# A change to a kernel

A Trainium2 kernel in raw Bass. Each change is traced through the code before it is run; then its result is given, and at the end why.

## The inputs

From the reference program:

~~~python
D_MODEL = 1024
BATCH = 1
SEQ = 512
DEPTH = 1
HEAD_DIM = 64
A_Q_HEADS = 6
A_KV_HEADS = 2
A_GROUPS = A_Q_HEADS // A_KV_HEADS
B_Q_HEADS = 6
B_KV_HEADS = 2
B_GROUPS = B_Q_HEADS // B_KV_HEADS
M_HEADS = 4
N_MEM = 256
GRID_W = 64
Q_BLOCK = 128
WINDOW = 128
ROPE_THETA = 10000.0
N_BRANCHES = 3
N_EXPERTS = 32
TOP_K = 4
D_EXPERT = D_MODEL
SWIGLU_ALPHA = 1.702
SWIGLU_LIMIT = 7.0
MOE_BLOCK = 128
EPS = 1e-6
A_Q = A_Q_HEADS * HEAD_DIM
A_KV = A_KV_HEADS * HEAD_DIM
B_Q = B_Q_HEADS * HEAD_DIM
B_KV = B_KV_HEADS * HEAD_DIM
M_Q = M_HEADS * HEAD_DIM
GATE_W = N_BRANCHES * D_MODEL
IN_WIDTH = A_Q + 2 * A_KV + B_Q + 2 * B_KV + M_Q + GATE_W
kernel_name = "hybrid_gated_gqa_window_memory_moe_encoder"
_drawn_inputs = setup_inputs
def setup_inputs(seed: int = 0) -> dict:
    key = jax.random.key(seed)
    ks = jax.random.split(key, 24)
    f32 = jnp.float32
    w = lambda k, shape, fan_in: jax.random.normal(k, shape, f32) * fan_in ** -0.5
    gain = lambda k, shape: 1.0 + 0.02 * jax.random.normal(k, shape, f32)
    small = lambda k, shape, sc: sc * jax.random.normal(k, shape, f32)
    L = DEPTH
    return {
        "x": jax.random.normal(ks[0], (BATCH, SEQ, D_MODEL), f32),
        "mem": jax.random.normal(ks[1], (BATCH, N_MEM, D_MODEL), f32),
        "norm_mix": gain(ks[2], (L, D_MODEL)),
        "w_in": w(ks[3], (L, D_MODEL, IN_WIDTH), D_MODEL),
        "q_norm_a": gain(ks[4], (L, HEAD_DIM)),
        "k_norm_a": gain(ks[5], (L, HEAD_DIM)),
        "sink_b": small(ks[6], (L, B_Q_HEADS), 0.5),
        "norm_mem": gain(ks[7], (L, D_MODEL)),
        "w_mem_kv": w(ks[8], (L, D_MODEL, 2 * M_Q), D_MODEL),
        "w_branch_a": w(ks[9], (L, A_Q, D_MODEL), A_Q),
        "w_branch_b": w(ks[10], (L, B_Q, D_MODEL), B_Q),
        "w_branch_m": w(ks[11], (L, M_Q, D_MODEL), M_Q),
        "w_out": w(ks[12], (L, D_MODEL, D_MODEL), D_MODEL),
        "norm_ffn": gain(ks[13], (L, D_MODEL)),
        "w_router": w(ks[14], (L, D_MODEL, N_EXPERTS), D_MODEL),
        "b_router": small(ks[15], (L, N_EXPERTS), 0.01),
        "w_gate_up": w(ks[16], (L, N_EXPERTS, D_MODEL, 2 * D_EXPERT), D_MODEL),
        "b_gate_up": small(ks[17], (L, N_EXPERTS, 2 * D_EXPERT), 0.02),
        "w_down": w(ks[18], (L, N_EXPERTS, D_EXPERT, D_MODEL), D_EXPERT),
        "b_down": small(ks[19], (L, N_EXPERTS, D_MODEL), 0.02),
        "norm_final": gain(ks[20], (D_MODEL,)),
    }
def setup_inputs(seed=0):
    import zlib
    import numpy as np
    out = dict(_drawn_inputs(seed))
    spreads = {}
    factors = {'norm_mix': 3.018,
     'q_norm_a': 6.422,
     'k_norm_a': 7.023,
     'sink_b': 61.576,
     'norm_mem': 5.471,
     'b_gate_up': 18.361,
     'b_down': 21.312,
     'norm_final': 8.678,
     'norm_ffn': 4.428,
     'b_router': 6.634}
    for name, (base, spread) in spreads.items():
        noise = np.random.default_rng([zlib.crc32(name.encode()), seed]).standard_normal(out[name].shape)
        drawn = base * np.exp(spread * noise) if base else spread * noise
        out[name] = __import__('jax').numpy.asarray(drawn.astype(out[name].dtype))
    for name, factor in factors.items():
        out[name] = (out[name] * factor).astype(out[name].dtype)
    return out
~~~

## The kernel

This version passes the check below. Parts that the changes do not touch are left out, as marked.

~~~python
from contextlib import ExitStack
import numpy as np
import concourse.bass as bass
from concourse import mybir
ALU = mybir.AluOpType
ACT = mybir.ActivationFunctionType
AX_X = mybir.AxisListType.X
F32 = mybir.dt.float32
F32R = mybir.dt.float32r
BF16 = mybir.dt.bfloat16
I32 = mybir.dt.int32
U32 = mybir.dt.uint32
P = 128
D = 1024
SEQ = 512
TB = SEQ // P
KD = D // P
N_MEM = 256
MB = N_MEM // P
HD = 64
# ... lines 21 to 31 left out
SLOTS = 96
QUARTER = 32
TRIOS = SLOTS // QUARTER
QCOLS = D // 4
MAX_JOBS = (SEQ * TOP_K + N_EXP * (SLOTS - 1)) // SLOTS + 1
MOST_BLOCKS = -(-SEQ // SLOTS)
MIN_PAIRS = SEQ * TOP_K // SLOTS // 2
# ... lines 39 to 47 left out
def constants():
# ... lines 49 to 64 left out
    cols[:, 5] = p // QUARTER
    cols[:, 6] = p
    cols[:, 7] = 1.0
    before = (p[:, None] < p[None, :]).astype(np.float32)
# ... lines 69 to 71 left out
    engine, depth = p // 8, 2 * (p % 4) + p % 8 // 4
# ... lines 73 to 85 left out
def encoder_kernel(nc, x, mem, norm_mix, w_in, q_norm_a, k_norm_a, sink_b, norm_mem, w_mem_kv,
# ... lines 87 to 89 left out
    with ctx:
        KIB = 1024
        base = -(-nc.sbuf_base // 32) * 32
        ctx.enter_context(nc.sbuf_tensor("whole_sbuf", [P, (nc.sbuf_usable_end - base - 64) // 4], F32))
        def sb(name, shape, dt, at):
            return nc.alloc_sbuf_tensor_at(name, shape, dt, offset=base + at)
# ... lines 96 to 159 left out
        bias_sb = sb("bias_sb", [P, 2, QCOLS], F32, 204 * KIB)
# ... lines 161 to 170 left out
        before = small("before", [P, P], F32)
# ... lines 172 to 179 left out
        one_hot = small("one_hot", [P, TB, N_EXP, TOP_K], F32)
        place_hot = sb("place_hot", [P, TB, N_EXP, TOP_K], F32, 112 * KIB)
        chosen = small("chosen", [P, TB, N_EXP], F32)
        chosen_sum = small("chosen_sum", [P, TB + 1, N_EXP], F32)
        count_gt = small("count_gt", [P, MOST_BLOCKS, N_EXP], F32)
        blocks = small("blocks", [P, N_EXP], F32)
        blocks_end = small("blocks_end", [P, N_EXP], F32)
        blocks_start = small("blocks_start", [P, N_EXP], F32)
        job_ge = small("job_ge", [N_EXP, NJ], F32)
        job_lt = small("job_lt", [N_EXP, NJ], F32)
        job_hot = small("job_hot", [N_EXP, NJ], F32)
        place = small("place", [P, TB, N_EXP], F32)
        dest = small("dest", [P, CHOICES], F32)
        dest_job = small("dest_job", [P, CHOICES], I32)
        dest_jobf = small("dest_jobf", [P, CHOICES], F32)
        dest_slot = small("dest_slot", [P, CHOICES], F32)
        dest_vals = small("dest_vals", [P, CHOICES, 2], F32)
        rank_0 = small("rank_0", [P, TB], F32)
        chosen_0 = small("chosen_0", [P, TB], F32)
        taken_0 = small("taken_0", [P, TB], F32)
        left_at = at
        x2_left = small("x2_left", [P, KD // 2, P], F32)
        slot_hot_0 = sb("slot_hot_0", [P, TB, P], F32, left_at)
        assert at <= 128 * KIB
        slot_hot = sb("slot_hot", [P, CHOICES, P], F32, 172 * KIB)
        job_vals = sb("job_vals", [P, CHOICES, 2, NJ], F32, 180 * KIB)
        job_hots = sb("job_hots", [P, CHOICES, NJ], F32, 187 * KIB)
        gate_e = sb("gate_e", [P, TB, N_EXP], F32, 190 * KIB + 512)
        GU_AT = (96, 104, 64, 72, 80, 88, 32, 40, 48, 56, 128, 136, 144, 152, 112, 120)
        DN_AT = (0, 8, 16, 24)
        gu_pair = [sb(f"gu_pair{i}", [P, 4 * D], F32, at * KIB) for i, at in enumerate(GU_AT[0::2])]
        dn_pair = [sb(f"dn_pair{i}", [P, 4 * D], F32, at * KIB) for i, at in enumerate(DN_AT[0::2])]
        gu_w = [gu_pair[i // 2][:, (i % 2) * 2 * D:(i % 2 + 1) * 2 * D] for i in range(16)]
        dn_w = [dn_pair[i // 2][:, (i % 2) * 2 * D:(i % 2 + 1) * 2 * D] for i in range(4)]
        xt = sb("xt", [P, TRIOS, KD, QUARTER], F32, 160 * KIB)
        slot_table = sb("slot_table", [P, 2, NJ], F32, 164 * KIB)
        sum_rows = sb("sum_rows", [P, NJ, TRIOS], I32, 164 * KIB + 448)
        slot_gates = sb("slot_gates", [P, NJ, TRIOS], F32, 164 * KIB + 1120)
# ... lines 218 to 223 stand in the diff
        same_slot = sb("same_slot", [P, TRIOS, P], F32, 196 * KIB)
        slot_of = sb("slot_of", [P, 2, P], F32, 201 * KIB)
        y_sb = sb("y_sb", [P, TRIOS, QCOLS], F32, 188 * KIB)
        at = 192 * KIB
        job_table = small("job_table", [1, 2, 64], I32)
        mark_sb = small("mark_sb", [1, 1], F32)
        mark_act = small("mark_act", [1, 1], F32)
        sg_mark = small("sg_mark", [1, 1], F32)
        y_gate = small("y_gate", [P, 2, TRIOS], F32)
        last_row = small("last_row", [P, TB, TRIOS], F32)
        table_end = small("table_end", [1, 1], F32)
        limits = small("limits", [P, 3], F32)
        slot_rows = small("slot_rows", [P, NJ], I32)
        no_rows = small("no_rows", [P, TRIOS], I32)
        gather_row_0 = small("gather_row_0", [P, 1], I32)
        gather_row = small("gather_row", [P, 2, TRIOS], I32)
        sum_row = small("sum_row", [P, 2, TRIOS], I32)
        row_miss = small("row_miss", [P, NJ], F32)
        row_miss_0 = small("row_miss_0", [P, 1], F32)
        assert at <= 196 * KIB
        xf = sb("xf", [P, TB, D], F32, 96 * KIB)
        final_gain = sb("final_gain", [P, D], F32, 202 * KIB)
        final_stat = sb("final_stat", [P, 3, TB], F32, 206 * KIB + 1824)
        f_ss, f_rt, f_rstd = (final_stat[:, n, :] for n in range(3))
        down_bias = sb("down_bias", [P, D], F32, 160 * KIB)
        y_hi_last = sb("y_hi_last", [P, TRIOS, QCOLS], F32R, 170 * KIB)
        y_lo_last = sb("y_lo_last", [P, TRIOS, QCOLS], F32R, 184 * KIB)
        token_hot = sb("token_hot", [P, TRIOS, TB, P], F32R, 177 * KIB)
        xf_squares = sb("xf_squares", [P, D], F32, 0)
        LOGITS_BANK = (4, 5, 6, 3)
        ps = ctx.enter_context(nc.psum_tensor("ps", [P, 8, 512], F32))
        h2_rows = nc.dram_tensor("h2_rows", (SEQ + SLOTS, D), F32).ap()
        x_rows = nc.dram_tensor("x_rows", (SEQ + SLOTS, D), F32).ap()
        x_left_in = [sem(f"x_left_in{t}") for t in range(TB)]
        x_right_in = [sem(f"x_right_in{t}") for t in range(TB)]
        mem_in = sem("mem_in")
        const_in = sem("const_in")
# ... lines 261 to 290 left out
        gemm_ps = sem("gemm_ps")
# ... lines 292 to 357 left out
        down_bias_in = sem("down_bias_in")
        y_hi_ready = sem("y_hi_ready")
        y_lo_ready = sem("y_lo_ready")
# ... lines 361 to 364 left out
        xf_ready = sem("xf_ready")
# ... lines 366 to 369 left out
        act_ready = sem("act_ready")
        act_t_done = sem("act_t_done")
        y_ready = sem("y_ready")
# ... lines 373 to 418 left out
        def split_high(act, u, parts=(0, 1)):
            if u >= 2:
                act.wait_ge(gemm_ps, GEMMS[u - 1])
            for n in parts:
                a, b = halves(u)[n]
                act.wait_ge(*((first_in, 16) if u == a == 0 else (raw_in[u % 2], RAW_BASE[u])))
                nc.scalar.activation(wh[u % 2][:, a * COLS:b * COLS], raw[u % 2][:, a * COLS:b * COLS],
                                     ACT.Copy).then_inc(wh_done, 1)
# ... lines 427 to 444 left out
        ITEM_STEP = {n: s for s, n in ITEM_AT.items()}
# ... lines 446 to 450 left out
        DN_PARTS = KD // 2
        GU_PAIRS = KD // 2
        DN_PAIRS = DN_PARTS // 2
        PARTS = KD + DN_PARTS
# ... lines 455 to 461 left out
        def _(sp):
# ... lines 463 to 507 left out
            sp.dma_start(h2_rows[SEQ:SEQ + SLOTS, :], x[0, 0:SLOTS, :]).then_inc(rows_out, 16)
# ... lines 509 to 547 left out
            for t in range(TB):
                sp.dma_start(xf[:, t, :], x_rows[t * P:(t + 1) * P, :]).then_inc(xf_in[t], 16)
            for t in range(TB - 1):
                sp.wait_ge(out_ready, t + 1)
                sp.dma_start(out[0, t * P:(t + 1) * P, :], xf[:, t, :]).then_inc(out_done, 16)
            for n in range(2):
                sp.wait_ge(out_ready, TB + n)
                sp.dma_start(out[0, SEQ - P:SEQ, n * COLS:(n + 1) * COLS], xf[:, TB - 1, n * COLS:(n + 1) * COLS]).then_inc(out_done, 16)
            sp.wait_ge(out_done, 16 * (TB + 1))
        @block.scalar
        def _(act):
# ... lines 559 to 587 left out
            def take_proj(u, pieces, row=0):
                for t in range(UNIT_TB[u]):
# ... lines 590 to 592 left out
                    for dst, a, b in pieces(t):
# ... lines 594 to 597 left out
                        ins = nc.scalar.activation(dst, src, ACT.Copy, scale=row_rstd[:, row + t:row + t + 1])
# ... lines 599 to 607 left out
            def take_item(n):
                kind, _, slot = ITEMS[n]
                bank = 4 + n % 2 if n < 4 else 6 + (ITEM_STEP[n] // TB + 1) % 2
                act.wait_ge(qk_ps, n + 1)
                nc.scalar.activation(k_t[:] if kind == "k" else q_t[:, slot, :], ps[:, bank, :], ACT.Copy).then_inc(qk_done, 1)
# ... lines 613 to 624 left out
            def take_probs_t(s):
# ... lines 626 to 629 left out
                for g in range(2):
                    act.wait_ge(pt_ps, 2 * s + g + 1)
                    nc.scalar.activation(probs_t[:, s % 2, g, lo:hi, :], ps[:, 4 + g, 0:(hi - lo) * P].rearrange("p (c q) -> p c q", q=P),
                                         ACT.Copy).then_inc(pt_done, 1)
            def take_y(n):
                act.wait_ge(y_ps, TB * (n + 1))
                nc.scalar.activation(y_t[:, TWO_HEADS[n][2], :], ps[:, 6 + n % 2, :], ACT.Copy).then_inc(y_done, 1)
# ... lines 637 to 656 left out
            nc.scalar.activation(y_hi[:], y_t[:], ACT.Copy).then_inc(y_hi_done, 1)
            def take_merged(ks):
                for k in ks:
                    act.wait_ge(mt_ps, k + 1)
                    nc.scalar.activation(h_hi[:, k, :], ps[:, k, :], ACT.Copy).then_inc(m_hi_done, 1)
# ... lines 662 to 673 left out
            def keep_bias(e):
                nc.scalar.activation(bias_now[:], bias_all[:, e, :, :].rearrange("p e h c -> p e (h c)"), ACT.Copy).then_inc(bias_kept, 1)
# ... lines 676 to 688 left out
            def take_x2(t):
# ... lines 690 to 692 left out
                nc.scalar.activation(x2_t[:, 4:8, :], ps[:, 1, :].rearrange("p (k m) -> p k m", k=4),
                                     ACT.Copy).then_inc(x2t_a, 1)
# ... lines 695 to 706 left out
            def take_xt(j):
                act.wait_ge(x_ps, j + 1)
                nc.scalar.activation(xt[:].rearrange("p g k t -> p k g t"),
                                     ps[:, 6:8, :].rearrange("p h n -> p (h n)").rearrange("p (k t g) -> p k g t", k=KD, g=4)[:, :, 0:TRIOS, :],
                                     ACT.Copy).then_inc(xt_done, 1)
            def sigmoid(j):
                nc.scalar.activation(sg_sb[:], ps[:, 0:TRIOS, 0:QCOLS], ACT.Relu, bias=limits[:, 0:1], scale=-1.0).then_inc(under_limit, 1)
                act.wait_ge(under_limit, j + 1)
                nc.scalar.activation(sg_sb[:], sg_sb[:], ACT.Sigmoid, bias=limits[:, 1:2], scale=-ALPHA).then_inc(sg_ready, 1)
            def seed(j):
# ... lines 717 to 720 left out
                nc.scalar.activation(ps[:, 0:TRIOS, :], bias_sb[:].rearrange("p (a h) n -> p a (h n)", a=1).to_broadcast([P, TRIOS, COLS]),
                                     ACT.Copy).then_inc(seeded, 1)
            def keep_gate(j, b):
                nc.scalar.activation(y_gate[:, b:b + 1, :], slot_gates[:, bass.ds(j, 1), :], ACT.Copy).then_inc(gate_kept, 1)
            act.wait_ge(cleared, 1)
            seed(0)
            act.wait_ge(limits_ready, 1)
            take_xt(0)
            act.wait_ge(table_ready, 1)
            e = act.value_load(job_table[0:1, 0, 1:2], min_val=0, max_val=N_EXP - 1)
            keep_bias(bass.ds(e, 1))
            act.wait_ge(gate_t_ps, 1)
            nc.scalar.activation(gate_t[:].rearrange("p t n -> p (t n)"), ps[:, 4, :], ACT.Copy).then_inc(gate_t_ready, 1)
            nc.scalar.activation(sg_mark[:], ones[0:1, 0:1], ACT.Sigmoid)
            wait_part(act, 0, KD - 1)
            sigmoid(0)
            take_xt(1)
            seed(1)
            act.wait_ge(sum_rows_ready, 1)
            pairs_but_one = act.value_load(job_table[0:1, 1, 1:2], min_val=MIN_PAIRS - 1, max_val=NJ // 2 - 1)
            with act.Fori(0, pairs_but_one) as i:
                for b in range(2):
                    j = i * 2 + b
                    act.wait_ge(y_ready, j + 1)
                    keep_gate(j, b)
                    act.wait_ge(bias_turned, j + 2)
                    e = act.value_load(job_table[0:1, 0, bass.ds(j + 2, 1)], min_val=0, max_val=N_EXP - 1)
                    keep_bias(bass.ds(e, 1))
                    act.wait_ge(act_ready, j + 1)
                    wait_part(act, i, stream(b, KD - 1))
                    sigmoid(j + 1)
                    seed(j + 2)
            keep_gate(pairs_but_one * 2, 0)
            act.wait_ge(act_ready, pairs_but_one * 2 + 1)
            wait_part(act, pairs_but_one, stream(0, KD - 1))
            sigmoid(pairs_but_one * 2 + 1)
            act.wait_ge(y_ready, pairs_but_one * 2 + 1)
            keep_gate(pairs_but_one * 2 + 1, 1)
            nc.scalar.activation(mark_act[:], ones[0:1, 0:1], ACT.Sqrt).then_inc(last_gate_kept, 1)
            act.wait_ge(last_gate_kept, 1)
# ... lines 761 to 767 stand in the diff
                    act.wait_ge(xf_ready, t + 1)
# ... lines 769 to 775 stand in the diff
                nc.scalar.activation(f_rt[:, t:t + 1], f_ss[:, t:t + 1], ACT.Sqrt, bias=limits[:, 2:3], scale=1.0 / D).then_inc(frt_ready, 1)
        @block.gpsimd
        def _(pool):
            step = Tally(pool, pool_chain)
            pool.dma_start(band[:, 0:2, :], fixed[:, 3 * P + 8:5 * P + 8].rearrange("p (a n) -> p a n", a=2)).then_inc(band_in, 16)
            pool.dma_start(ident_b[:], fixed[:, 0:P]).then_inc(band_in, 16)
            nc.gpsimd.memset(ones[:], 1.0)
            nc.gpsimd.memset(band[:, 2, :], MASKED).then_inc(ones_ready, 1)
            def mark(n):
                pool.wait_ge(marked, n)
                nc.gpsimd.tensor_tensor(mark_sb[:], ones[0:1, 0:1], ones[0:1, 0:1], ALU.mult).then_inc(marked, 1)
            def keep_gather_row(s, j):
                nc.gpsimd.tensor_tensor(gather_row[:, s:s + 1, :], sum_rows[:, bass.ds(j, 1), :], no_rows[:].rearrange("p (a g) -> p a g", a=1),
                                        ALU.add).then_inc(rows_kept, 1)
            def keep_sum_row(s, j):
                nc.gpsimd.tensor_tensor(sum_row[:, s:s + 1, :], sum_rows[:, bass.ds(j, 1), :], no_rows[:].rearrange("p (a g) -> p a g", a=1),
                                        ALU.add).then_inc(rows_kept, 1)
            def gather(s, rows):
                nc.gpsimd.indirect_dma_start(out=xg[s][:], out_offset=None, in_=h2_rows,
                                             in_offset=bass.IndirectOffsetOnAxis(ap=rows, axis=0),
                                             bounds_check=SEQ - 1, oob_is_err=False).then_inc(xg_in[s], 16)
            def gather_quarters(s):
                for g in range(TRIOS):
                    nc.gpsimd.indirect_dma_start(out=xq[s][:, g, :], out_offset=None, in_=h2_rows.rearrange("r (q n) -> (r q) n", q=4),
                                                 in_offset=bass.IndirectOffsetOnAxis(ap=gather_row[:, s, g:g + 1], axis=0),
                                                 bounds_check=4 * SEQ - 1, oob_is_err=False).then_inc(xg_in[s], 16)
            def add_rows(s):
                for g in range(TRIOS):
                    nc.gpsimd.indirect_dma_start(out=x_rows.rearrange("r (q n) -> (r q) n", q=4),
                                                 out_offset=bass.IndirectOffsetOnAxis(ap=sum_row[:, s, g:g + 1], axis=0),
                                                 in_=y_sb[:, g, :], in_offset=None, bounds_check=4 * SEQ - 1, oob_is_err=False,
                                                 compute_op=ALU.add).then_inc(added, 16)
            pool.dma_start(x_rows[SEQ:SEQ + SLOTS, :], x[0, 0:SLOTS, :]).then_inc(added, 16)
            pool.wait_ge(h2_done, TB)
            nc.gpsimd.memset(limits[:, 0:1], LIMIT)
            nc.gpsimd.memset(limits[:, 1:2], LIMIT_SIG)
            nc.gpsimd.memset(limits[:, 2:3], EPS).then_inc(limits_ready, 1)
            nc.gpsimd.memset(no_rows[:], 0).then_inc(marked, 1)
# ... lines 814 to 831 left out
            def scatter(j, b):
                pool.wait_ge(y_ready, j + 2)
# ... lines 834 to 858 left out
        def _(dve):
# ... lines 860 to 871 left out
            nc.vector.tensor_scalar(row_ms[:, 0:6], row_ss[:, 0:6], 1.0 / D, EPS, ALU.mult, ALU.add).then_inc(ms_ready, 1)
# ... lines 873 to 885 left out
            step.link(nc.vector.tensor_reduce(head_ss[:], squares[:].rearrange("p t (h d) -> p (t h) d", d=HD), AX_X, ALU.add))
            nc.vector.tensor_scalar(head_ss[:], head_ss[:], 1.0 / HD, EPS, ALU.mult, ALU.add).then_inc(ms_ready, 1)
# ... lines 888 to 897 left out
            def rotate(t, c0, table, by_cos, by_sin, groups):
# ... lines 899 to 908 left out
                total = nc.vector.tensor_tensor(v, by_cos[:], by_sin[:], ALU.add)
# ... lines 910 to 920 left out
            def maxima(s):
# ... lines 922 to 928 left out
                if kind == "b":
                    dve.wait_ge(max_ready, s + 1)
                    nc.vector.tensor_tensor(sink_arg[:, s % 2, :], neg_max[:, s % 2, :], of_pair(sinks, j), ALU.add).then_inc(arg_ready, 1)
            def normalise(s):
# ... lines 933 to 935 left out
                if kind == "b":
                    dve.wait_ge(sink_done, s - FIRST_B + 1)
                    step.link(nc.vector.tensor_tensor(total, total, sink_exp[:, s % 2, :], ALU.add))
# ... lines 939 to 961 left out
            for i in range(6):
# ... lines 963 to 968 left out
                for t in range(TB):
# ... lines 970 to 980 left out
                    nc.vector.tensor_tensor(m, m, gated[:, t % 2, :], ALU.add).then_inc(merge_done, 1)
# ... lines 982 to 985 left out
            def add_x(n, t):
                dve.wait_ge(gemm_ps, GEMMS[16 + n] + t + 1)
                v = x2[:, t, n * COLS:(n + 1) * COLS]
                nc.vector.tensor_tensor(v, v, ps[:, 4 * n + t, :], ALU.add).then_inc(x2_done, 1)
            def norm_h2(t):
                dve.wait_ge(sq2_done, t + 1)
                nc.vector.tensor_scalar(row_ms[:, t:t + 1], row_ss[:, t:t + 1], 1.0 / D, EPS, ALU.mult, ALU.add).then_inc(ms2_ready, 1)
# ... lines 993 to 1005 left out
            def take_top(t):
                dve.wait_ge(lg_ps, t + 1)
                bank = LOGITS_BANK[t]
                step.link(nc.vector.scalar_tensor_tensor(out=logits[:, t, :], in0=ps[:, bank, 0:N_EXP], scalar=row_rstd[:, t:t + 1], in1=router_b[:],
                                                         op0=ALU.mult, op1=ALU.add))
# ... lines 1011 to 1014 left out
                else:
                    step.link(ins)
                    step.inc(nc.vector.tensor_tensor(taken_0[:, t + 1:t + 2], taken_0[:, t:t + 1], chosen_0[:, t:t + 1], ALU.add))
# ... lines 1018 to 1023 left out
            def choose(t):
                step.link(nc.vector.tensor_tensor(one_hot[:, t, :, :], experts,
                                                  top_if[:, t:t + 1, 0:TOP_K].to_broadcast([P, N_EXP, TOP_K]), ALU.is_equal))
                step.link(nc.vector.tensor_reduce(chosen[:, t, :], one_hot[:, t, :, :], AX_X, ALU.add))
                ins = nc.vector.tensor_tensor(chosen_sum[:, t + 1, :], chosen_sum[:, t, :], chosen[:, t, :], ALU.add)
# ... lines 1029 to 1039 left out
            step.inc(nc.vector.tensor_scalar(dest_vals[:, :, 0].rearrange("p (t k) -> p t k", t=TB),
                                             cols[:, 0:TB].rearrange("p (t a) -> p t a", a=1).to_broadcast([P, TB, TOP_K]), 1.0, None, ALU.add))
            def turn_bias(j):
                dve.wait_ge(bias_kept, j + 1)
                nc.vector.transpose(bias_sb[:].rearrange("p h (i c) -> p h c i", c=8),
                                    bias_now[:].rearrange("p a (h c) -> p h c a", h=2).to_broadcast([P, 2, 8, QUARTER])).then_inc(bias_turned, 1)
# ... lines 1046 to 1059 left out
            step.link(nc.vector.scalar_tensor_tensor(out=rank_0[:], in0=ps[:, 7, 0:TB], scalar=1.0, in1=chosen_0[:], op0=ALU.add, op1=ALU.mult))
# ... lines 1061 to 1065 left out
            nc.vector.scalar_tensor_tensor(out=gather_row_0[:, 0:1], in0=row_miss_0[:], scalar=-1.0, in1=ps[:, 2, 0:1],
                                           op0=ALU.add, op1=ALU.add).then_inc(row_0_ready, 1)
            dve.wait_ge(place_ps, 1)
            for m in range(MOST_BLOCKS):
                step.inc(nc.vector.tensor_scalar(count_gt[:, m, :], ps[:, 0, P:P + N_EXP], float(SLOTS * m), None, ALU.is_gt))
            dve.wait_ge(dve_chain, step.n)
            step.link(nc.vector.tensor_reduce(blocks[:], count_gt[:].rearrange("p m e -> p e m"), AX_X, ALU.add))
            step.link(nc.vector.tensor_scalar(blocks[:, 0:1], blocks[:, 0:1], 1.0, None, ALU.max))
            step.link(nc.vector.tensor_tensor_scan(blocks_end[:], ones[:, 0:N_EXP], blocks[:], 0.0, ALU.mult, ALU.add))
            nc.vector.tensor_tensor(blocks_start[:], blocks_end[:], blocks[:], ALU.subtract).then_inc(blocks_ready, 1)
            step.inc(nc.vector.tensor_scalar(job_table[0:1, 1, 1:2], blocks_end[0:1, N_EXP - 1:N_EXP], 0.5, -0.75, ALU.mult, ALU.add))
            dve.wait_ge(blocks_ready, 1)
            step.link(nc.vector.scalar_tensor_tensor(out=place[:], in0=blocks_start[:].rearrange("p (a e) -> p a e", a=1).to_broadcast([P, TB, N_EXP]), scalar=float(SLOTS),
                                                     in1=ps[:, 0, 0:P].rearrange("p (t e) -> p t e", t=TB), op0=ALU.mult, op1=ALU.add))
# ... lines 1080 to 1090 left out
            for t in range(TB):
                step.inc(nc.vector.tensor_reduce(dest[:, t * TOP_K:(t + 1) * TOP_K], place_hot[:, t, :, :].rearrange("p e k -> p k e"), AX_X, ALU.add))
            dve.wait_ge(dve_chain, step.n)
            step.link(nc.vector.tensor_scalar(dest_job[:], dest[:], 1.0 / SLOTS, 0.5 / SLOTS - 0.5, ALU.mult, ALU.add))
            step.link(nc.vector.tensor_copy(dest_jobf[:], dest_job[:]))
            step.inc(nc.vector.scalar_tensor_tensor(out=dest_slot[:], in0=dest_jobf[:], scalar=-float(SLOTS), in1=dest[:],
                                                    op0=ALU.mult, op1=ALU.add))
# ... lines 1098 to 1101 left out
            def number_hots():
# ... lines 1103 to 1110 left out
                nc.vector.tensor_reduce(gate_e[:], place_hot[:], AX_X, ALU.add).then_inc(gate_e_ready, 1)
            def take_slots():
# ... lines 1113 to 1115 left out
                nc.vector.scalar_tensor_tensor(out=slot_rows[:], in0=row_miss[:], scalar=-1.0, in1=ps[:, 5, 0:NJ],
                                               op0=ALU.add, op1=ALU.add).then_inc(slots_ready, 1)
                nc.vector.scalar_tensor_tensor(out=slot_table[:, 0, :], in0=row_miss[:], scalar=-1.0, in1=ps[:, 5, 0:NJ],
                                               op0=ALU.add, op1=ALU.add).then_inc(slot_table_ready, 1)
            def take_sum_rows():
# ... lines 1121 to 1123 left out
                nc.vector.tensor_scalar(sum_rows[:], parts[:, 0, :, :], 4.0, cols[:, 5:6], ALU.mult, ALU.add).then_inc(sum_rows_ready, 1)
            def turn_act(j):
                dve.wait_ge(act_ready, j + 1)
                nc.vector.transpose(act_t[:], act_sb[:]).then_inc(act_t_done, 1)
# ... lines 1128 to 1130 left out
            def clamp(j):
                dve.wait_ge(under_limit, j + 1)
                nc.vector.tensor_scalar(lin_sb[:], ps[:, 0:TRIOS, QCOLS:2 * QCOLS], LIMIT, -LIMIT, ALU.min, ALU.max).then_inc(l_ready, 1)
            def activate(j):
                dve.wait_ge(sg_ready, j + 1)
                nc.vector.scalar_tensor_tensor(out=sg_sb[:], in0=ps[:, 0:TRIOS, 0:QCOLS], scalar=LIMIT, in1=sg_sb[:],
                                               op0=ALU.min, op1=ALU.mult).then_inc(gs_ready, 1)
                dve.wait_ge(l_ready, j + 1)
                dve.wait_ge(gs_ready, j + 1)
                nc.vector.scalar_tensor_tensor(out=act_sb[:].rearrange("p (c x) -> p x c", c=KD), in0=lin_sb[:].rearrange("p g (i c) -> p (g i) c", c=KD),
                                               scalar=1.0, in1=sg_sb[:].rearrange("p g (i c) -> p (g i) c", c=KD),
                                               op0=ALU.add, op1=ALU.mult).then_inc(act_ready, 1)
            def take_y(j, b):
                dve.wait_ge(gate_kept, j + 1)
                dve.wait_ge(added, j * (16 * TRIOS) + 16)
                nc.vector.tensor_tensor(y_sb[:], ps[:, 3:3 + TRIOS, 0:QCOLS], y_gate[:, b, :].rearrange("p (g a) -> p g a", a=1).to_broadcast([P, TRIOS, QCOLS]),
                                        ALU.mult).then_inc(y_ready, 1)
            number_hots()
            nc.vector.tensor_copy(same_slot[:].rearrange("p g (q t) -> p g q t", q=4),
                                  ident[:].rearrange("p (t g q) -> p g q t", g=4, q=1)[:, 0:TRIOS, :, :].to_broadcast([P, TRIOS, 4, QUARTER])).then_inc(same_slot_ready, 1)
            dve.wait_ge(limits_ready, 1)
            nc.vector.memset(table_end[:], 0.0).then_inc(y_ready, 1)
            take_slots()
            dve.wait_ge(seeded, 1)
            turn_bias(1)
            wait_part(dve, 0, KD - 1)
            clamp(0)
            activate(0)
            turn_act(0)
            take_sum_rows()
            pairs_but_one = dve.value_load(job_table[0:1, 1, 1:2], min_val=MIN_PAIRS - 1, max_val=NJ // 2 - 1)
            with dve.Fori(0, pairs_but_one) as i:
                for b in range(2):
                    j = i * 2 + b
                    dve.wait_ge(seeded, j + 2)
                    turn_bias(j + 2)
                    wait_part(dve, i, stream(b, KD - 1))
                    dve.wait_ge(act_t_done, j + 1)
                    clamp(j + 1)
                    activate(j + 1)
                    turn_quarters(b, i)
                    wait_part(dve, i, stream(b, PARTS - 1))
                    take_y(j, b)
                    turn_act(j + 1)
            wait_part(dve, pairs_but_one, stream(0, KD - 1))
            dve.wait_ge(act_t_done, pairs_but_one * 2 + 1)
# ... lines 1177 to 1182 stand in the diff
            dve.wait_ge(last_row_ready, TB)
            for t in range(TB):
                for g in range(TRIOS):
# ... lines 1186 to 1205 stand in the diff
            def norm(t):
                inverse(t)
                nc.vector.scalar_tensor_tensor(out=xf[:, t, :], in0=xf[:, t, :], scalar=f_rstd[:, t:t + 1], in1=final_gain[:],
                                               op0=ALU.mult, op1=ALU.mult).then_inc(out_ready, 1)
            for t in range(TB - 1):
                add_last(t)
            for t in range(TB - 1):
                norm(t)
# ... lines 1214 to 1220 stand in the diff
        def _(pe):
            def three(bank, hi, lo, w_hi, w_lo, start, stop):
                nc.tensor.matmul(bank, hi, w_hi, start=start, stop=False)
                nc.tensor.matmul(bank, hi, w_lo, start=False, stop=False)
                return nc.tensor.matmul(bank, lo, w_hi, start=False, stop=stop)
            def gemm(u, hi, lo, free, ks=None, ready=None, between=None):
                n_k = UNIT_K[u]
                ks = ks or range(n_k)
                mid = halves(u)[0][1]
                h_w, l_w = kview(wh[u % 2], n_k, COLS), kview(wl[u % 2], n_k, COLS)
                for t in range(UNIT_TB[u]):
                    free(t)
                    for k in ks:
                        if t == 0 and ready:
                            ready(k)
                        if t == 0 and k in (0, mid):
                            pe.wait_ge(wl_done, 2 * u + (2 if k else 1))
                        if between:
                            between(t, k)
                        m = slice(t * P, (t + 1) * P)
                        last = three(ps[:, BANK[u] + t, :], hi[:, k, m], lo[:, k, m], h_w[:, k, :], l_w[:, k, :], k == 0, k == n_k - 1)
                    if ks[-1] == n_k - 1:
                        last.then_inc(gemm_ps, 1)
            def turn(bank, col, src):
                n = src.shape[0]
                return nc.tensor.transpose(ps[0:src.shape[1], bank, col:col + n], src, ident[0:n, 0:n])
            pe.wait_ge(ident_in, 16)
            pe.wait_ge(gains_in, 48)
            turn(0, 0, gain_rows[:]).then_inc(tr_ps_gain, 1)
            pe.wait_ge(gains_ready, 1)
            def warm_up(bank, n):
                for _ in range(n):
                    nc.tensor.matmul(ps[:, bank, 3 * P:4 * P], ones[:], ones[:], start=True, stop=True)
            pe.wait_ge(ones_ready, 1)
            warm_up(7, 8)
            def turn_x(ks, arrived):
                for t in range(TB):
                    pe.wait_ge(arrived[t], 16)
# ... lines 1259 to 1277 left out
            def item(n):
                kind, c0, _ = ITEMS[n]
                if n < 4:
                    bank = 4 + n % 2
                    if n >= 2:
                        pe.wait_ge(qk_done, n - 1)
                else:
                    at_pair = ITEM_STEP[n] // TB
                    bank = 6 + (at_pair + 1) % 2
# ... lines 1287 to 1293 left out
                for c in range(TB):
                    src = kv_mem[:, c % 2, (c // 2) * P:(c // 2 + 1) * P] if kind == "m" else proj[:, c, c0:c0 + P]
                    last = turn(bank, c * P, src)
                last.then_inc(qk_ps, 1)
            def scores(s):
# ... lines 1299 to 1309 left out
                for g in range(2):
                    rows, bank = slice(HD * g, HD * (g + 1)), 2 * (s % 2) + g
                    q_b = q_t[rows, slot, qb * P:(qb + 1) * P]
                    if kind == "b":
                        lo, hi, off = window(qb)
                        last = nc.tensor.matmul(ps[:, bank, off * P:(off + hi - lo) * P], q_b, k_t[rows, lo * P:hi * P],
                                                start=True, stop=False, skip_group_check=True)
                    else:
                        keys = q_t[rows, 5, (slot - GROUPS) * N_MEM:(slot - GROUPS + 1) * N_MEM] if kind == "m" else k_t[rows, :]
                        last = nc.tensor.matmul(ps[:, bank, 0:WIDTH[kind]], q_b, keys, start=True, stop=True)
                if kind == "b":
                    for g in range(2):
                        bank = 2 * (s % 2) + g
                        nc.tensor.matmul(ps[:, bank, 0:P], ident_b[:], band[:, 0 if qb else 2, :],
                                         start=False, stop=False, skip_group_check=True)
                        last = nc.tensor.matmul(ps[:, bank, 2 * P:3 * P], ident_b[:], band[:, 1 if qb < TB - 1 else 2, :],
# ... lines 1326 to 1339 left out
            def times_v(s):
# ... lines 1341 to 1356 left out
                for c in range(lo, hi):
                    for g in range(2):
                        rows = slice(HD * g, HD * (g + 1))
                        last = nc.tensor.matmul(ps[rows, 6 + n % 2, qb * P:(qb + 1) * P], v[c][:, rows], probs_t[:, s % 2, g, c, :],
# ... lines 1361 to 1372 left out
            gemm(3, mem_hi, mem_lo, lambda t: None, between=first_scores)
# ... lines 1374 to 1382 left out
            def turn_merged(ks, free):
                if ks[0]:
                    pe.wait_ge(merge_done, 4 * TB)
                for k in ks:
                    free(k)
# ... lines 1388 to 1458 left out
            gemm(17, h_hi, h_lo, lambda t: None, between=router_between)
# ... lines 1460 to 1475 left out
                             skip_group_check=True)
            nc.tensor.matmul(ps[:, 0, 0:P], before[:], chosen[:].rearrange("p t e -> p (t e)"), start=False, stop=True,
                             skip_group_check=True).then_inc(place_ps, 1)
            stay_awake(6)
            pe.wait_ge(blocks_ready, 1)
            turn(1, 0, blocks_end[:])
            turn(1, P, blocks_start[:]).then_inc(blocks_ps, 1)
            stay_awake(3)
            pe.wait_ge(hot_ready, 1)
            nc.tensor.matmul(ps[0:1, 3, 0:NJ], cols[0:N_EXP, 6:7], job_hot[:], start=True, stop=True).then_inc(hot_ps, 1)
            for g in range(TRIOS):
                last = nc.tensor.matmul(ps[:, g, :], ident_b[:], ident_b[:].rearrange("p (a n) -> p a n", a=1).to_broadcast([P, 4, P]),
                                        start=True, stop=True)
            last.then_inc(cleared, 1)
            stay_awake(2)
            def slot_tables(k):
                if k == 2:
                    pe.wait_ge(vals_ready, 1)
                    for c in range(CHOICES):
                        last = nc.tensor.matmul(ps[:, 5, 0:2 * NJ], slot_hot[:, c, :], job_vals[:, c, :, :].rearrange("p v j -> p (v j)"),
                                                start=c == 0, stop=c == CHOICES - 1)
                    last.then_inc(slots_ps, 1)
                    pe.wait_ge(gate_e_ready, 1)
                    for t in range(TB):
                        for q in range(4):
                            last = nc.tensor.matmul(ps[QUARTER * q:QUARTER * (q + 1), 4, t * P:(t + 1) * P], gate_e[:, t, :], ident[:], start=True, stop=True, skip_group_check=True)
                    last.then_inc(gate_t_ps, 1)
            def turn_tokens(s):
                for k in range(KD):
                    last = turn(6 + k // 4, (k % 4) * P, xg[s][:].rearrange("s (p k) -> s k p", k=KD)[:, k, :])
                last.then_inc(x_ps, 1)
            def spread_slots():
                pe.wait_ge(slot_table_ready, 1)
                pe.wait_ge(same_slot_ready, 1)
                for g in range(TRIOS):
                    last = nc.tensor.matmul(ps[:, 3, g * 2 * NJ:(g + 1) * 2 * NJ], same_slot[:, g, :], slot_table[:].rearrange("p v j -> p (v j)"),
                                            start=True, stop=True, skip_group_check=True)
# ... lines 1513 to 1520 stand in the diff
                for k in range(KD):
                    w = gu_w[s * KD + k]
                    if k % 2 == 0:
                        pe.wait_ge(gu_in[s * GU_PAIRS + k // 2], loads * 16)
                    for g in range(TRIOS):
                        for q in range(4):
                            last = nc.tensor.matmul(ps[quarter(q), g, :], xt[:, g, k, :],
                                                    w.rearrange("p (h n) -> p h n", h=2)[:, :, q * QCOLS:(q + 1) * QCOLS],
# ... lines 1529 to 1536 stand in the diff
                        pe.wait_ge(dn_in[c // 2], j * 16 + 16)
# ... lines 1538 to 1544 stand in the diff
                    between(c)
            pe.wait_ge(xg_in[0], 16)
            turn_tokens(0)
            pe.wait_ge(table_ready, 1)
            gate_up(0, 0, 1, slot_tables)
            pe.wait_ge(xg_in[1], 16)
            turn_tokens(1)
            spread_slots()
            pairs_but_one = pe.value_load(job_table[0:1, 1, 1:2], min_val=MIN_PAIRS - 1, max_val=NJ // 2 - 1)
            with pe.Fori(0, pairs_but_one) as i:
                for b in range(2):
                    j = i * 2 + b
# ... lines 1557 to 1572 stand in the diff
                for y_part, ready in ((y_hi_last, y_hi_ready), (y_lo_last, y_lo_ready)):
                    for g in range(TRIOS):
                        pe.wait_ge(ready, g + 1)
                        for q in range(4):
                            last = nc.tensor.matmul(last_part(t, q), token_hot[quarter(q), g, t, :], y_part[quarter(q), g, :],
                                                    start=False, stop=y_part is y_lo_last and g == TRIOS - 1, skip_group_check=True)
                last.then_inc(last_ps, 1)
            pe.wait_ge(gate_t_ready, 1)
# ... lines 1581 to 1591 stand in the diff
                if t == TB - 1:
                    pe.wait_ge(xf_in[t], 16)
                    for q in range(4):
                        nc.tensor.matmul(last_part(t, q), ident[:], xf[:, t, q * QCOLS:(q + 1) * QCOLS], start=False, stop=False, skip_group_check=True)
                last_rows(t)
_INS = ["x", "mem", "norm_mix", "w_in", "q_norm_a", "k_norm_a", "sink_b", "norm_mem", "w_mem_kv", "w_branch_a", "w_branch_b",
        "w_branch_m", "w_out", "norm_ffn", "w_router", "b_router", "w_gate_up", "b_gate_up", "w_down", "b_down", "norm_final"]
def kernel(**inputs):
    import concourse.bacc as bacc
    from concourse.bass_utils import run_bass_kernel_spmd
    nc = bacc.Bacc("TRN2", target_bir_lowering=False, num_devices=1)
    fixed, rope = constants()
    arrays, args = {}, []
    for name, a in [(n, inputs[n]) for n in _INS] + [("fixed", fixed), ("rope", rope)]:
        a = np.ascontiguousarray(a)
        arrays[f"in_{name}"] = a
        args.append(nc.dram_tensor(f"in_{name}", a.shape, mybir.dt.from_np(a.dtype), kind="ExternalInput").ap())
    out = nc.dram_tensor("out_x", (1, SEQ, D), F32, kind="ExternalOutput").ap()
    encoder_kernel(nc, *args, out)
    r = run_bass_kernel_spmd(nc, [arrays], core_ids=[0])
    return r.results[0]["out_x"]
~~~

## The check

Each version is built for the chip and then run in the instruction-level simulator with its race detector on. The run must end, and the outputs must be finite and agree with the reference within bounds. A version can fail by a data race, a semaphore race, a deadlock, NaN or inf, wrong values, a read of memory that it has not written, or a refusal by the build. The simulator fills memory that was never written with NaN and refuses most reads of bytes that still belong to an earlier tile.

## Change 1, to the kernel above

~~~diff
--- before.py
+++ after.py
@@ -218,6 +218,7 @@
         xg = [sb(f"xg{i}", [P, D], F32, (166 + 4 * i) * KIB) for i in range(2)]
         xq = [sb(f"xq{i}", [P, TRIOS, QCOLS], F32, (166 + 4 * i) * KIB) for i in range(2)]
         act_t = sb("act_t", [P, KD * SLOTS], F32, 174 * KIB)
+        last_act_t = sb("last_act_t", [P, KD * SLOTS], F32, 160 * KIB)
         lin_sb = sb("lin_sb", [P, TRIOS, QCOLS], F32, 177 * KIB)
         sg_sb = sb("sg_sb", [P, TRIOS, QCOLS], F32, 180 * KIB)
         act_sb = sb("act_sb", [P, KD * SLOTS], F32, 184 * KIB)
@@ -761,7 +762,7 @@
             act.wait_ge(gate_kept, pairs_but_one * 2 + 2)
             wait_part(act, pairs_but_one, stream(0, PARTS + DN_PARTS - 1))
             for g in range(TRIOS):
-                nc.scalar.activation(y_hi_last[:, g, :], ps[:, 4 + g, 0:QCOLS], ACT.Copy,
+                nc.scalar.activation(y_hi_last[:, g, :], ps[:, g, 0:QCOLS], ACT.Copy,
                                      scale=y_gate[:, 1, g:g + 1]).then_inc(y_hi_ready, 1)
             for t in range(TB):
                 if t < TB - 1:
@@ -769,7 +770,7 @@
                     rows = xf[:, t, :].rearrange("p (h n) -> p h n", h=4)
                 else:
                     act.wait_ge(last_ps, TB)
-                    rows = ps[:, 4:8, 0:QCOLS]
+                    rows = ps[:, 0:4, 0:QCOLS]
                 nc.scalar.activation(xf_squares[:].rearrange("p (h n) -> p h n", h=4), rows, ACT.Square,
                                      accum_out=f_ss[:, t:t + 1]).then_inc(fsq_done, 1)
                 act.wait_ge(fsq_done, t + 1)
@@ -1177,6 +1178,7 @@
             clamp(pairs_but_one * 2 + 1)
             activate(pairs_but_one * 2 + 1)
             dve.wait_ge(act_ready, pairs_but_one * 2 + 2)
+            nc.vector.transpose(last_act_t[:], act_sb[:]).then_inc(act_t_done, 1)
             dve.wait_ge(rows_kept, pairs_but_one * 4 + 3)
             for t in range(TB):
                 nc.vector.tensor_scalar(last_row[:, t, :], sum_row[:, 1, :], cols[:, 5:6], -4.0 * P * t, ALU.subtract, ALU.add).then_inc(last_row_ready, 1)
@@ -1186,20 +1188,19 @@
                     nc.vector.tensor_scalar(token_hot[:, g, t, :], counter[:], 4.0, last_row[:, t, g:g + 1], ALU.mult,
                                             ALU.is_equal).then_inc(token_hot_ready, 1)
             wait_part(dve, pairs_but_one, stream(0, PARTS - 1))
-            turn_act(pairs_but_one * 2 + 1)
             take_y(pairs_but_one * 2, 0)
             dve.wait_ge(act_t_done, pairs_but_one * 2 + 2)
             dve.wait_ge(gate_kept, pairs_but_one * 2 + 2)
             for g in range(TRIOS):
                 dve.wait_ge(y_hi_ready, g + 1)
-                nc.vector.scalar_tensor_tensor(out=y_lo_last[:, g, :], in0=ps[:, 4 + g, 0:QCOLS], scalar=y_gate[:, 1, g:g + 1],
+                nc.vector.scalar_tensor_tensor(out=y_lo_last[:, g, :], in0=ps[:, g, 0:QCOLS], scalar=y_gate[:, 1, g:g + 1],
                                                in1=y_hi_last[:, g, :].bitcast(F32), op0=ALU.mult, op1=ALU.subtract).then_inc(y_lo_ready, 1)
             dve.wait_ge(fgain_in, 16)
             def add_last(t):
                 dve.wait_ge(xf_in[t], 16)
                 dve.wait_ge(last_ps, t + 1)
                 v = xf[:, t, :].rearrange("p (h n) -> p h n", h=4)
-                nc.vector.tensor_tensor(v, v, ps[:, 4 * (t % 2):4 * (t % 2) + 4, 0:QCOLS], ALU.add).then_inc(xf_ready, 1)
+                nc.vector.tensor_tensor(v, v, ps[:, 4 - 4 * (t % 2):8 - 4 * (t % 2), 0:QCOLS], ALU.add).then_inc(xf_ready, 1)
             def inverse(t):
                 dve.wait_ge(frt_ready, t + 1)
                 step.link(nc.vector.reciprocal(f_rstd[:, t:t + 1], f_rt[:, t:t + 1]))
@@ -1214,7 +1215,7 @@
             inverse(TB - 1)
             for n in range(2):
                 cols_n = slice(n * COLS, (n + 1) * COLS)
-                nc.vector.scalar_tensor_tensor(out=xf[:, TB - 1, cols_n].rearrange("p (h n) -> p h n", h=2), in0=ps[:, 4 + 2 * n:6 + 2 * n, 0:QCOLS],
+                nc.vector.scalar_tensor_tensor(out=xf[:, TB - 1, cols_n].rearrange("p (h n) -> p h n", h=2), in0=ps[:, 2 * n:2 * n + 2, 0:QCOLS],
                                                scalar=f_rstd[:, TB - 1:TB], in1=final_gain[:, cols_n].rearrange("p (h n) -> p h n", h=2),
                                                op0=ALU.mult, op1=ALU.mult).then_inc(out_ready, 1)
         @block.tensor
@@ -1513,8 +1514,8 @@
                 last.then_inc(sum_ps, 1)
             def quarter(q):
                 return slice(QUARTER * q, QUARTER * (q + 1))
-            def act_part(k, g):
-                return act_t[:, k * SLOTS + QUARTER * g:k * SLOTS + QUARTER * (g + 1)]
+            def act_part(a, k, g):
+                return a[:, k * SLOTS + QUARTER * g:k * SLOTS + QUARTER * (g + 1)]
             def gate_up(j, s, loads, between):
                 pe.wait_ge(xt_done, j + 1)
                 pe.wait_ge(seeded, j + 1)
@@ -1529,8 +1530,8 @@
                                                     start=False, stop=k == KD - 1, skip_group_check=True)
                     last.then_inc(gemm_ps, 1)
                     between(k)
-            def down(j, bank, between):
-                pe.wait_ge(y_ready, j + 1)
+            def down(j, bank, a, free, between):
+                pe.wait_ge(y_ready, free)
                 pe.wait_ge(act_t_done, j + 1)
                 for c in range(DN_PARTS):
                     if c % 2 == 0:
@@ -1538,7 +1539,7 @@
                     for h in range(2):
                         for g in range(TRIOS):
                             for q in range(4):
-                                last = nc.tensor.matmul(ps[quarter(q), bank + g, 0:QCOLS], act_part(2 * c + h, g),
+                                last = nc.tensor.matmul(ps[quarter(q), bank + g, 0:QCOLS], act_part(a, 2 * c + h, g),
                                                         dn_w[c][:, h * D + q * QCOLS:h * D + (q + 1) * QCOLS],
                                                         start=c == 0 and h == 0, stop=c == DN_PARTS - 1 and h == 1, skip_group_check=True)
                     last.then_inc(gemm_ps, 1)
@@ -1557,16 +1558,14 @@
                     gate_up(j + 1, 1 - b, i + 1 + b, lambda k: None)
                     if b == 0:
                         pe.wait_ge(sum_rows_ready, 1)
-                    down(j, 3, lambda q: None)
+                    down(j, 3, act_t, j + 1, lambda q: None)
             j = pairs_but_one * 2
             gate_up(j + 1, 1, pairs_but_one + 1, lambda k: None)
-            down(j, 3, lambda q: None)
+            down(j, 3, act_t, j + 1, lambda q: None)
             def last_part(t, q):
-                return ps[:, 4 * (t % 2) + q, 0:QCOLS]
+                return ps[:, 4 - 4 * (t % 2) + q, 0:QCOLS]
             def down_biases(t):
                 for q in range(4):
-                    if t == 0 and q == 3:
-                        pe.wait_ge(y_ready, j + 2)
                     nc.tensor.matmul(last_part(t, q), gate_t[quarter(q), t, :], down_bias[quarter(q), q * QCOLS:(q + 1) * QCOLS],
                                      start=True, stop=False, skip_group_check=True)
             def last_rows(t):
@@ -1581,11 +1580,16 @@
             pe.wait_ge(down_bias_in, 16 * TB)
             pe.wait_ge(l_ready, pairs_but_one * 2 + 2)
             pe.wait_ge(gs_ready, pairs_but_one * 2 + 2)
-            down_biases(0)
-            down(j + 1, 4, lambda q: None)
+            def first_biases(c):
+                if c == DN_PARTS - 2:
+                    pe.wait_ge(y_ready, j + 2)
+                    down_biases(0)
+            down(j + 1, 0, last_act_t, j + 1, first_biases)
             pe.wait_ge(token_hot_ready, TB * TRIOS)
             last_rows(0)
             for t in range(1, TB):
+                if t == 1:
+                    pe.wait_ge(y_lo_ready, TRIOS)
                 if t >= 2:
                     pe.wait_ge(xf_ready, t - 1)
                 down_biases(t)
~~~

### Trace

1. Hunks in order.
- New `last_act_t`, [128, 768] fp32, at 160 KiB.
- ScalarE: `y_hi_last` reads banks 0-2 instead of 4-6.
- ScalarE: the t=3 Square reads banks 0-3 instead of 4-7.
- VectorE: a new transpose `act_sb` to `last_act_t`, incrementing `act_t_done`.
- VectorE: the last `turn_act` goes, with its wait on `act_ready`; `y_lo_last` reads banks 0-2; `add_last(t)` reads banks 4-7 for even t, 0-3 for odd t.
- VectorE: the final norm reads banks 0-3.
- TensorE: `act_part` takes a buffer; `down` takes a buffer and a `y_ready` value.
- TensorE: `last_part` swaps parity; the wait on `y_ready` leaves `down_biases`.
- TensorE: the last `down` writes banks 0-2 from `last_act_t`; `down_biases(0)` moves inside it at c=2; a new wait on `y_lo_ready` at t=1.

2. Notation: p = `pairs_but_one`, J = 2p; the last jobs are J and J+1. `y_ready` starts at 1 from the memset, and `take_y(j)` raises it to j+2. With p = 10, J = 20.

3. Bytes of `last_act_t`: 8 × 96 × 4 = 3072, so 160-163 KiB. `xt` is 3 × 8 × 32 × 4 = 3072 bytes at 160 KiB, the same range. `down_bias` is 1024 × 4 = 4096 bytes at 160 KiB, so 160-164 KiB. These three names now share 160-163 KiB. The address lies inside existing allocations, so no growth. The operands have the shape and dtype of `act_t`, fp32 in SBUF, for VectorE's transpose and TensorE's stationary operand.

4. Does the transpose overwrite `xt` while TensorE reads it? The last reader is `gate_up(J+1)`. The transpose follows `dve.wait_ge(act_ready, pairs_but_one * 2 + 2)`, met by `activate(J+1)`, which follows `wait_part(dve, pairs_but_one, stream(0, KD - 1))`. By its arguments this is the `gemm_ps` count after k=7 of that `gate_up`; the helper's lines are left out. On that reading `xt` is dead. The read of `act_sb` is closed by the same `act_ready` wait.

5. Can `down_bias` and `last_act_t` both be alive? TensorE's tail in order:
- `pe.wait_ge(down_bias_in, 16 * TB)`: the `down_bias` data has landed.
- `down(j + 1, 0, last_act_t, j + 1, first_biases)` waits `act_t_done` ≥ J+2 = 22. Turns of jobs 0 to 20 give 21, so the 22nd increment is the new transpose. It has finished writing 160-163 KiB.
- c=0, 1, 2 read `last_act_t` parts k=0 to 5.
- `between(2)`: `down_biases(0)` reads `down_bias[quarter(q), q * QCOLS:(q + 1) * QCOLS]`. For q=0 that is partitions 0-31, bytes 160-161 KiB; q=1 partitions 32-63, 161-162 KiB; q=2 partitions 64-95, 162-163 KiB; q=3 partitions 96-127, 163-164 KiB.
- c=3 reads `last_act_t` parts k=6, 7: columns 576-767, bytes 2304-3071 of the row, all partitions.
- `down_biases(1)` to `(3)` read `down_bias` again.

The transpose writes all 128 partitions over 160-163 KiB. So the regions of q=0, 1, 2 must hold biases at c=2 and later, while holding activations from c=0 to c=3. Both writers finish before the first read of either. One of them destroys the other's data on every schedule.

6. Which writer is last, and does anything order them? The DMA that fills `down_bias` and increments `down_bias_in` is in lines left out. Since it overlays `xt`, it must follow the last `gate_up`. It cannot wait on the new transpose through a new wait, as the diff touches no DMA queue. Could an existing wait order it? A wait on `act_t_done` ≥ J+2 has no printed sign, and in the passing code `act_t` (174-177 KiB) does not overlap `down_bias`. In the other direction, the printed VectorE lines between `clamp(pairs_but_one * 2 + 1)` and the transpose wait on `under_limit`, `sg_ready`, `l_ready`, `gs_ready` and `act_ready`; none on `down_bias_in`. TensorE's wait on `down_bias_in` precedes only `down(J+1)`, which lies after every TensorE increment that the transpose depends on. No printed line orders the DMA write against the VectorE write of the same bytes. The Trainium skill, "Trainium Architecture — The Big Picture", states that engines run in parallel and synchronise only through semaphores. This is a write against a write with no edge; without the simulator's checks it would end in wrong biases or wrong activations.

7. Banks 0-2 for the last `down`. Earlier users: `clamp(J+1)` and the first half of `activate(J+1)` on VectorE, the Relu of `sigmoid(J+1)` on ScalarE. TensorE waits `l_ready` ≥ J+2 and `gs_ready` ≥ J+2; `clamp` waited `under_limit` ≥ J+2, which covers the Relu. No `seed(J+2)` follows on ScalarE: the loop's last trip, i = p−1, b=1, has j = J−1 and seeds J+1. The weaker `y_ready` ≥ J+1 is harmless, since `take_y(J)` reads banks 3-5 and this `down` leaves them alone.

8. Written-bits in banks 0-2: `start=c == 0 and h == 0` on each (g, q). The Trainium skill, "PSUM — Partial Sum Buffer", says such a matmul clears bits over its bank and its own quadrants only. Each (bank g, quadrant q) holds one group. `down_biases(0)` starts groups in banks 4-7, so the open groups in 0-2 keep their bits for c=3.

9. `down_biases(0)` into banks 4-7. Banks 4, 5 are read by `take_y(J)`; `pe.wait_ge(y_ready, j + 2)` = 22 closes that. Banks 6, 7 were read by `take_xt` before `xt_done`, which `gate_up(J+1)` waits on. Cycle? `take_y(J)` needs `gate_kept` ≥ J+1, `added`, and the `gemm_ps` count of `down(J)`. `keep_gate(J, 0)` comes before `sigmoid(J+1)`; none depends on `down(J+1)`. The `token_hot` work before it waits on `rows_kept`, whose producers are partly left out and unchanged.

10. Tail, t by t. t=0: banks 4-7, `add_last(0)` reads `4 - 0 : 8 - 0`, matching. t=1: `last_part` gives banks 0-3; banks 0-2 are read by `y_hi_last` and `y_lo_last`. `pe.wait_ge(y_lo_ready, TRIOS)` covers VectorE, and each of those waited `y_hi_ready` ≥ g+1, covering ScalarE. Bank 3 is freed by the `y_ready` wait of step 9. t=2: banks 4-7 after `xf_ready` ≥ 1. t=3: banks 0-3 after `xf_ready` ≥ 2; the Square reads `ps[:, 0:4]` after `last_ps` ≥ 4, and the norm reads banks 0-1, 2-3 after `frt_ready` ≥ 4. Indices agree.

11. ScalarE reading bank g+1 while VectorE reads bank g, 0-2: different banks, chained by `y_hi_ready`. The `gemm_ps` count per `down` stays four, so `stream(0, PARTS + DN_PARTS - 1)` still marks c=3. The removed `turn_act` took its `act_ready` wait, which already stands above the new transpose, and `act_t_done` still totals J+2.

12. Weighing. The PSUM swap and the counts close. The one fault is `last_act_t` placed over `down_bias`, with both read during the last `down`. A failure is expected on every schedule. The first sign should be the unordered pair of writes, DMA and transpose, to 160-163 KiB, which the race detector should report before any matmul reads them. Should the unseen DMA lines order the two, the failure would instead be wrong values or a refused read of the other tensor's bytes. The forecast is a data race.

Verdict before the run: it fails with a data race (chance of passing: 3 in 100).

### Result

The version failed with a data race.

~~~text
RaceCondition: Single-core race (core 0)
WRITE(last_act_t_174) without proper synchronization with prior op WRITE(down_bias_199) that updates down_bias_in to 16, but this WRITE only waited on down_bias_in >= 0. The prior op is SDMA packets on HWDGE queue of SP (qSPDynamicHW) engines 0,1,2,3,4,5,6,7,8,9,10,11,12,13,14,15 (#253 on engine 0).
Prior Instruction I-530 :  SP DMACopy wait:S[gemm_ps]>=R[SP_tmp_527] out=[dt.float32@down_bias_199_set:[[1024, 32], [1, 1024]]] in=[dt.float32@in_b_down_set:[[1024, 32], [1, 1024]]] queue=qSPDynamicHW mode=Copy oob_is_err=True cce_op=AluOpType.bypass single_packet=False ant_dge_precooked=True  update:S[down_bias_in]+=16
Current Instruction I-2687 : DVE StreamTranspose wait:S[act_ready]>=R[DVE_tmp_2677] out=[dt.float32@last_act_t_174_set:[[768, 128], [1, 768]]] in=[dt.float32@act_sb_177_set:[[768, 128], [1, 768]]]  update:S[act_t_done]++1
~~~

## Trying a fix

Steps 5 and 6 found it: I-530 fills `down_bias`, I-2687 writes `last_act_t` over it, unordered. Both must stay live, so ordering cannot help. `last_act_t` needs other bytes: 64-67 KiB hold `gu_pair` weights of job J, dead after its `gate_up`; no printed tail tensor lies there.

~~~diff
--- before.py
+++ after.py
@@ -219,5 +219,5 @@
         xq = [sb(f"xq{i}", [P, TRIOS, QCOLS], F32, (166 + 4 * i) * KIB) for i in range(2)]
         act_t = sb("act_t", [P, KD * SLOTS], F32, 174 * KIB)
-        last_act_t = sb("last_act_t", [P, KD * SLOTS], F32, 160 * KIB)
+        last_act_t = sb("last_act_t", [P, KD * SLOTS], F32, 64 * KIB)
         lin_sb = sb("lin_sb", [P, TRIOS, QCOLS], F32, 177 * KIB)
         sg_sb = sb("sg_sb", [P, TRIOS, QCOLS], F32, 180 * KIB)
~~~

The transpose now writes bytes that only `gate_up(J)` read last; VectorE has waited for `gemm_ps` of the later `gate_up(J+1)`, so those reads and their load are behind it. `xf` begins at 96 KiB, clear of the new buffer. The main risk is a left-out weight load past job J+1, which is unlikely. A second fault in the PSUM swap is possible, but the waits and counts close. A pass is expected. Chance of passing: 88 in 100.

The patched version passed the check.

The run confirms that 64-67 KiB serve `last_act_t`, and the bank swap ran with it; the patched version was not run on a chip. The patch cures the fault: `last_act_t` no longer shares bytes with `down_bias` or with any printed tensor that is still live, and no wait was added. It gives up no part of the change. That no weight load past job J+1 reaches `gu_pair` at 64 KiB was likely, its lines being left out, as are those that place some other tensors; the race detector reported no race over these bytes.

## Why change 1 failed

A DMA's write and VectorE's write of the same bytes need an order made by semaphore waits, directly or through a chain; the message reports that the two writes had none. In the passing kernel `turn_act` wrote `act_t` at 174-177 KiB, clear of `down_bias`, so no edge was needed.

A chip would be harmed too (not run): both tensors are read after both writes, so in the shared bytes at least one of them has lost its data, whichever write comes last. The Trainium skill, "Trainium Architecture — The Big Picture", calls unsynchronised concurrent access to the same memory a real hazard.

The trace in hindsight. Steps 5 and 6 decided it, and they hold.

Step 6 rested on the left-out DMA lines; the message settles that doubt, since the DMA waits on `gemm_ps` and the transpose is not ordered after it. Steps 4 and 11 read `wait_part` and `stream` by their arguments, and step 9 leaned on the partly unseen producers of `rows_kept`. The patched version keeps those lines and passed in the simulator, as did the bank swap of steps 7 to 10. The trace named no second fault.

To carry over. When a change adds or moves an SBUF tensor at a hand-picked offset, list every tensor whose byte range overlaps it, including those filled by DMA, and check that their lifetimes are disjoint and that the last use of the one, read or write, is ordered before the first write of the other, through semaphore waits where different engines or DMAs make these accesses.
